# A change to a kernel

A Trainium2 kernel in raw Bass. Each change is traced through the code before it is run; then its result is given, and at the end why.

## The inputs

From the reference program:

~~~python
D_MODEL = 2048
BATCH = 1
SEQ = 256
DEPTH = 1
EPS = 1e-6
NSA_HEAD_DIM = 128
NSA_HEADS = D_MODEL // 256
NSA_KV_GROUPS = 2
NSA_HPG = NSA_HEADS // NSA_KV_GROUPS
NSA_WIDTH = NSA_HEADS * NSA_HEAD_DIM
NSA_KV_WIDTH = NSA_KV_GROUPS * NSA_HEAD_DIM
CMP_BLOCK = 32
CMP_STRIDE = 16
SLC_BLOCK = 64
SLC_TOPK = 16
WINDOW = 512
Q_BLOCK = 128
SEL_BIG = 1e6
RWKV_HEAD_DIM = 64
RWKV_HEADS = D_MODEL // 128
RWKV_WIDTH = RWKV_HEADS * RWKV_HEAD_DIM
W_RANK = 64
A_RANK = 64
G_RANK = 160
LNX_EPS = 64e-5
NSA_COLS = NSA_WIDTH + 6 * NSA_KV_WIDTH + 3 * NSA_HEADS
RWKV_COLS = 3 * RWKV_WIDTH + W_RANK + A_RANK + G_RANK
IN_COLS = NSA_COLS + RWKV_COLS
MIX_WIDTH = NSA_WIDTH + RWKV_WIDTH
MEM_TOKENS = 256
MEM_HEADS = 4
MEM_HEAD_DIM = D_MODEL // MEM_HEADS
N_GROUPS = 4
EXPERTS_PER_GROUP = 8
N_EXPERTS = N_GROUPS * EXPERTS_PER_GROUP
TOP_K_INNER = 2
EXPERT_FF = 256
kernel_name = "hymba_nsa_rwkv7_hiermoe_layer"
~~~

The reference program's inputs, by name, type and shape:

~~~text
x: float32 [1, 256, 2048]
mem: float32 [1, 256, 2048]
ln1_g: float32 [1, 2048]
w_in: float32 [1, 2048, 5944]
cmp_pos_k: float32 [1, 32, 128]
cmp_w1_k: float32 [1, 4096, 128]
cmp_w2_k: float32 [1, 128, 128]
cmp_pos_v: float32 [1, 32, 128]
cmp_w1_v: float32 [1, 4096, 128]
cmp_w2_v: float32 [1, 128, 128]
nsa_norm_g: float32 [1, 1024]
rwkv_mu: float32 [1, 3360]
rwkv_w0: float32 [1, 1024]
rwkv_w_up: float32 [1, 64, 1024]
rwkv_a0: float32 [1, 1024]
rwkv_a_up: float32 [1, 64, 1024]
rwkv_g_up: float32 [1, 160, 1024]
rwkv_k_k: float32 [1, 1024]
rwkv_k_a: float32 [1, 1024]
rwkv_r_k: float32 [1, 16, 64]
rwkv_lnx_g: float32 [1, 1024]
rwkv_lnx_b: float32 [1, 1024]
w_out: float32 [1, 2048, 2048]
ln_mem_g: float32 [1, 2048]
ln2_g: float32 [1, 2048]
wq_mem: float32 [1, 2048, 2048]
wk_mem: float32 [1, 2048, 2048]
wv_mem: float32 [1, 2048, 2048]
wo_mem: float32 [1, 2048, 2048]
ln3_g: float32 [1, 2048]
router_group_w: float32 [1, 2048, 4]
router_group_b: float32 [1, 4]
router_expert_w: float32 [1, 2048, 32]
router_expert_b: float32 [1, 32]
moe_w_gate: float32 [1, 32, 2048, 256]
moe_w_up: float32 [1, 32, 2048, 256]
moe_w_down: float32 [1, 32, 256, 2048]
lnf_g: float32 [2048]
~~~

## The kernel

This version passes the check below. Parts that the changes do not touch are left out, as marked.

~~~python
from contextlib import ExitStack
import concourse.bass as bass
from concourse import mybir
F32 = mybir.dt.float32
F32R = mybir.dt.float32r
I32 = mybir.dt.int32
ALU = mybir.AluOpType
ACT = mybir.ActivationFunctionType
AX = mybir.AxisListType
P = 128
T, D = 256, 2048
NT = T // P
NC = D // P
EPS = 1e-6
HD = 128
NH, NG = 8, 2
CMP, STRIDE = 32, 16
# ... lines 18 to 20 left out
CH = 64
# ... lines 22 to 25 left out
RW = 1024
MH, MHD = 4, 512
NGR, EPG, NE, FF = 4, 8, 32, 256
CAP = P
UC = 256
RING = 4
MRAW = 3
NPB = 6
PW = 1024
SPLITS = 3
# ... lines 36 to 38 left out
        self.sem, self.steps, self.n = sem, list(steps), 0
        self.value = {k: i + 1 for i, k in enumerate(self.steps)}
        assert len(self.value) == len(self.steps)
    def at(self, key):
        return self.sem, self.value[key]
    def mark(self, key):
        assert self.steps[self.n] == key, (self.steps[self.n], key)
        self.n += 1
        return self.sem, 1
def decoder_layer(nc, x_in, mem, ln1_g, w_in, cmp_pos_k, cmp_w1_k, cmp_w2_k, cmp_pos_v, cmp_w1_v,
# ... lines 49 to 53 left out
    with ctx:
        def sem(name):
            return ctx.enter_context(nc.semaphore(name))
        ARENA = 52992
# ... lines 58 to 61 left out
        def over(name, at, *dims, dtype=F32R):
            return nc.alloc_sbuf_tensor_at(name, [P, *dims], dtype, offset=arena_base + 4 * at)
        small_i = ctx.enter_context(nc.sbuf_tensor("small_i", [P, 128], I32))
        class Region:
            def __init__(self, start, end):
                self.at, self.end = start, end
            def take(self, *dims):
                n = 1
                for d in dims:
                    n *= d
                assert self.at + n <= self.end, (self.at, n, self.end)
                k = int(self.at >= FIXED)
                assert k or self.at + n <= FIXED
                v = arenas[k][:, self.at - k * FIXED:self.at + n - k * FIXED]
                self.at += n
                if len(dims) == 1:
                    return v
                names = "abcde"[:len(dims)]
                kw = {c: d for c, d in zip(names[1:], dims[1:])}
                return v.rearrange(f"p ({' '.join(names)}) -> p {' '.join(names)}", **kw)
        UN = NC * UC
        fixed = Region(0, FIXED)
        ring = fixed.take(RING, UN)
        hT_at = fixed.at
# ... lines 86 to 88 left out
        ident = fixed.take(P)
# ... lines 90 to 92 left out
        rms_s = fixed.take(2)
        rms_r = fixed.take(2)
        rms_p = fixed.take(2, 8)
# ... lines 96 to 106 left out
        nsa_end = r1.at
# ... lines 108 to 129 left out
        X = r1.take(2, 2, 4, CH)
        AM = r1.take(2, 4, CH)
        Ps = r1.take(2, 4, CH)
        S = r1.take(2, 2, CH)
# ... lines 134 to 136 left out
        r1.at = blk_at
# ... lines 138 to 146 left out
        keep2 = r2.at
# ... lines 148 to 169 left out
        r3 = Region(keep2, ARENA)
        r3b = Region(start, ARENA)
        xn = r3b.take(NT, D)
        assert r3b.at <= nsa_end
        x = r3.take(NT, D)
        x_end = r3.at
# ... lines 176 to 180 left out
        HU = UN // 2
        spl = [over(f"split{i}", at, 2, HU) for i, at in
               enumerate((MRAW * UN, nsa_end, nsa_end + UN))]
# ... lines 184 to 193 stand in the diff
            r5.take(*dims)
            return v
        osp = [take_over(f"down_hi_lo_{i}", 2, 512) for i in range(2)]
# ... lines 197 to 210 stand in the diff
            v = spl[i][:, part, :]
            return v if j == 2 else v.rearrange("p (c g n) -> p g c n", g=2, n=FF)
        lspl = [over(f"loop_split{i}", at, 2, HU) for i, at in
# ... lines 214 to 220 stand in the diff
        lg = r5.take(2, 36)
        gd_, ge, geq, goh = (r5.take(2, NGR) for _ in range(4))
        rmax, rtop, pg, m2, e2, w1_, w2_ = (r5.take(2) for _ in range(7))
        d8, eq8, o1, o2, c8 = (r5.take(2, EPG) for _ in range(5))
        rtmp = r5.take(2, NE)
        comb = r5.take(2, NE + EPG)
# ... lines 227 to 235 stand in the diff
            return ring[:, s, :]
        def unit_kc(s):
# ... lines 238 to 243 left out
        bank = [ctx.enter_context(nc.psum_tensor(f"bank{i}", [P, 512], F32)) for i in range(8)]
        def b2(i, n=2):
            return bank[i][:, :].rearrange("p (a b) -> p a b", a=n)
# ... lines 247 to 264 left out
        for g in range(NGRP):
            first = len(units)
# ... lines 267 to 288 left out
        moe_full = [sem(f"moe_raw_full{s}") for s in range(MRAW)]
# ... lines 290 to 297 left out
        s_out = sem("out_stored")
# ... lines 299 to 307 left out
        order = {u: n for n, u in enumerate(proj)}
# ... lines 309 to 311 left out
        pool_c = Progress(sem("pool_constants"), ["clear", "ident", "masks", "nsa", "moe"])
# ... lines 313 to 336 left out
            + [("yc", g), ("ve", g), ("out", g)]])
        pool_rw = Progress(sem("pool_rwkv"), [
# ... lines 339 to 352 stand in the diff
        HT = [(h, tt) for h in range(NH) for tt in range(NT)]
        NHT = len(HT)
# ... lines 355 to 378 left out
        dve_r = Progress(sem("dve_router"), ["h3lo", "gd", "m2", "routed", "posm", "most", "ovi"])
        act_r = Progress(sem("act_router"), ["h3hi", "ge", "e2"])
        act_hi, dve_lo = sem("moe_weights_hi"), sem("moe_weights_lo")
        pe_hu = sem("moe_half_units_read")
        BH = 6
        def half_unit(E, off):
            return off if E is None else BH * E + 4 + off
        def loads_of(E, off):
            return 1 if E is None else E + (2 if off < 4 else 1)
        pe_cm = sem("moe_weights_gathered")
        pe_hs, act_hs, dve_hs = sem("moe_gathered"), sem("moe_gathered_hi"), sem("moe_gathered_lo")
        act_th, dve_h1, dve_hid = sem("moe_tanh"), sem("moe_hidden_1"), sem("moe_hidden")
        pe_gt, dve_gt = sem("moe_onehots_transposed"), sem("moe_onehots_copied")
# ... lines 392 to 398 stand in the diff
                return pe_n.at(("n1", 7))
            if key == "mem":
# ... lines 401 to 429 left out
        def _(sp):
            def load(u):
                key, src, c0 = units[u]
# ... lines 433 to 435 left out
                dst = unit_kc(s)
                if key in ("x", "mem"):
                    src = (x_in if key == "x" else mem)[0].rearrange("(t p) d -> p t d", p=P)
# ... lines 439 to 500 left out
            for n, (_, w) in enumerate(LOOPS):
                wv_ = w.rearrange("(c p) n -> p c n", p=P)
                if n == 0:
# ... lines 504 to 506 left out
                    sp.wait_ge(*pe_n.at(("na", 3)))
                    sp.dma_start(x, x_in[0].rearrange("(t p) d -> p t d", p=P)).then_inc(s_x, 16)
                def load_looped(i, s):
                    sp.wait_ge(loop_lo, 4 * i + 2 * (NLU * n + s - 1))
                    sp.dma_start(unit_kc(s), wv_[:, :, bass.ds((2 * i + s) * UC, UC)]).then_inc(loop_full[s], 16)
                if n == 2:
# ... lines 513 to 515 left out
                    sp.dma_start(lnb, ln3_g[0].partition_broadcast(P)).then_inc(s_late, 16)
                    sp.dma_start(rw[:, :, 0:NGR], router_group_w[0].rearrange("(p c) n -> p c n", p=P)).then_inc(s_late, 16)
                    sp.dma_start(rw[:, :, NGR:], router_expert_w[0].rearrange("(p c) n -> p c n", p=P)).then_inc(s_late, 16)
                    sp.dma_start(rb[:, 0:NGR], router_group_b[0].partition_broadcast(P)).then_inc(s_late, 16)
                    sp.dma_start(rb[:, NGR:], router_expert_b[0].partition_broadcast(P)).then_inc(s_late, 16)
# ... lines 521 to 536 stand in the diff
                moe_split(BH * E)
                moe_load(gate_up, 0)
                moe_split(BH * E + 2)
                moe_load(gate_up, 1)
                moe_split(BH * E + 4)
                moe_load(down, 2)
            sp.wait_ge(pe_loop, NLT)
            for j in range(2):
                moe_load(0, j)
            for j in range(2):
# ... lines 547 to 569 stand in the diff
                key = units[u][0]
                b, s, half, c = bank[order[u] % 2], u % RING, m // NC, m % NC
                if m == 0:
# ... lines 573 to 575 left out
                    if order[u] >= 2:
                        pe.wait_ge(*act_proj.at(proj[order[u] - 2]))
# ... lines 578 to 603 left out
            def norm_transposes(name, src, nf):
                for f in range(nf):
                    tt, c4 = divmod(f, nf // 2)
                    if c4 == 0:
                        pe.wait_ge(*dve_n.at((name, "xn", tt)))
# ... lines 609 to 957 left out
            pe.wait_ge(*dve_n.at(("n3", "out", 7)))
# ... lines 959 to 963 left out
            pe.wait_ge(*dve_r.at("routed"))
# ... lines 965 to 967 left out
              .then_inc(*pe_r.mark("pos"))
# ... lines 969 to 1005 stand in the diff
                                       start=part == 0, stop=part == 1)
                    mm.then_inc(pe_sc, 1)
# ... lines 1008 to 1026 stand in the diff
                for f in range(2):
                    off = f if tail else 4 + f
                    split_ready(E, off)
                    sl = spl[(4 + off) % SPLITS]
                    for q in range(4):
                        for k, (a, b) in enumerate(PASSES):
# ... lines 1033 to 1073 stand in the diff
            A = nc.scalar.activation
            def root(name):
                act.wait_ge(*dve_n.at((name, "var")))
                A(rms_s, rms_r, ACT.Sqrt).then_inc(*act_n.mark((name, "sqrt")))
            def sumsq(name, src, n, junk):
                for tt in range(NT):
                    ins = A(junk, src[:, tt, 0:n], ACT.Square, accum_out=rms_s[:, tt:tt + 1])
                    if tt == 0:
                        act_self_(ins)
                ins.then_inc(*act_n.mark((name, "sq")))
                root(name)
            def copy_out(u):
# ... lines 1086 to 1099 left out
                else:
                    j = key[1]
                    if key[0] in ("vs", "vw"):
                        dst = vsw[:, ("vs", "vw").index(key[0])]
                    else:
                        into, at = {"q": (qT, 2 * j), "kc": (kvc, 0), "vc": (kvc, 2),
                                    "ks": (ksw, 0), "kw": (ksw, 2)}[key[0]]
                        dst = into[:, at:at + 2, :]
# ... lines 1108 to 1112 left out
            first = list(range(1, fill_of[0][0]))
# ... lines 1114 to 1296 left out
            act.wait_ge(*dve_n.at(("na", "out", 3)))
# ... lines 1298 to 1301 left out
            for f in range(8):
                tt, c4 = divmod(f, 4)
                act.wait_ge(*dve_n.at(("n2", "out", f)))
                o = (slice(None), slice(4 * c4, 4 * c4 + 4), slice(tt * P, tt * P + P))
                nc.scalar.copy(over_concat[o], hT[o]).then_inc(src_hi, 1)
            loop_weights(NLU, 1)
            loop_stream(1, out_copy=True)
            for h in range(MH):
                for tt in range(NT):
# ... lines 1311 to 1313 left out
                    A(mp[:, tt, :], bank[2 + tt][:, 0:T], ACT.Exp, bias=mst[:, tt, 1:2], scale=MHD ** -0.5,
                      accum_out=mst[:, tt, 2:3]).then_inc(*act_m.mark(("e", h, tt)))
                act.wait_ge(*pe_m.at(("t", h)))
                nc.scalar.copy(flat(mpT[:, h % 2]), bank[4][:, :]).then_inc(*act_m.mark(("t", h)))
# ... lines 1318 to 1322 left out
                    loop_weights(2 * NLU, 1)
            loop_stream(2, last=True)
# ... lines 1325 to 1353 stand in the diff
                else:
                    act.wait_ge(pe_sc, 8 * m + 2 * q - 2)
                nc.scalar.copy(osp[q % 2][:, 0, :], bank[4 + q][:, :]).then_inc(act_os, 1)
# ... lines 1357 to 1417 stand in the diff
                    else:
                        o = dst[:, tt, 0:n]
                        if order is by_partition:
# ... lines 1421 to 1429 stand in the diff
                nf = fills[name]
                for f in range(nf):
# ... lines 1432 to 1439 left out
                    ins.then_inc(*dve_n.mark((name, "out", f)))
# ... lines 1441 to 1491 left out
                V.tensor_tensor(tA, tD, tA, ALU.subtract).then_inc(*dve_rw.mark(("D", g)))
# ... lines 1493 to 1538 left out
                        V.tensor_tensor(o, o, bank[5 + 2 * i][:, :], ALU.add).then_inc(*dve_rw.mark(("X", g, lv, i)))
# ... lines 1540 to 1709 left out
            dve.wait_ge(s_late, 80)
            norm("n3", x, xn, D, gain=lnb, order=by_partition)
# ... lines 1712 to 1717 stand in the diff
            def first_only(dst, eq, w):
                n = w.shape[-1]
# ... lines 1720 to 1725 left out
            TT(gd_, lg[:, :, 0:NGR], bc(rmax.unsqueeze(2), 2, NGR), ALU.subtract).then_inc(*dve_r.mark("gd"))
# ... lines 1727 to 1740 left out
            V.tensor_reduce(m2, d8, AX.X, ALU.max).then_inc(*dve_r.mark("m2"))
# ... lines 1742 to 1758 left out
            ins.then_inc(*dve_r.mark("routed"))
            dve.wait_ge(*dve_r.at("routed"))
            dve.wait_ge(*pe_r.at("pos"))
            pg_ = posm[:, :, 0:NGR]
            link(V.scalar_tensor_tensor(out=pg_, in0=bank[3][:, 0:2 * 64].rearrange("p (a b) -> p a b", a=2)[:, :, 0:NGR],
# ... lines 1764 to 1769 stand in the diff
            dve.wait_ge(*dve_r.at("most"))
            link(TT(geq, pg_, bc(oflag.unsqueeze(1), 2, NGR), ALU.mult))
# ... lines 1772 to 1778 left out
            link(V.tensor_reduce(osum[:, 1:2], otmp4, AX.X, ALU.add))
            link(V.scalar_tensor_tensor(out=osum[:, 2:3], in0=osum[:, 0:1], scalar=-(NGR - 1.0), in1=osum[:, 1:2],
# ... lines 1781 to 1792 stand in the diff
                V.tensor_tensor(o[:, 1, :], bank[4 + q][:, :], o[:, 0, :].bitcast(F32), ALU.subtract).then_inc(dve_os, 1)
            def add(m, f):
                q, tt = divmod(f, 2)
# ... lines 1796 to 1812 stand in the diff
                V.scalar_tensor_tensor(out=hid, in0=thm, scalar=1.0, in1=bank[parity][:, 0:FF], op0=ALU.add,
                                       op1=ALU.mult).then_inc(dve_h1, 1)
# ... lines 1815 to 1866 stand in the diff
            down(last_group, 1)
            for f in range(8):
                add(last_group, f)
# ... lines 1870 to 1876 stand in the diff
            G_ = nc.gpsimd
            def select(ap, op, base, pattern, ch, fill=0.0):
# ... lines 1879 to 1881 left out
            G_.memset(tB[:, 0, 0:P], 0.0).then_inc(*pool_c.mark("clear"))
            link(G_.memset(ident, 0.0))
            link(select(ident, ALU.not_equal, 0, [[-1, P]], 1, fill=1.0))
            G_.memset(zraw, 0.0).then_inc(*pool_c.mark("ident"))
# ... lines 1886 to 1922 left out
            for g in range(NGRP):
# ... lines 1924 to 1939 left out
                for tt in range(NT):
                    pool.wait_ge(*dve_rw.at(("G", g, tt)))
# ... lines 1942 to 1945 left out
                for lv in LV[1:]:
                    pool.wait_ge(*pe_rw.at(("P", g, lv - 1)))
                    level(lv, 0, NT).then_inc(*pool_rw.mark(("AM", g, lv)))
# ... lines 1949 to 1952 left out
            G_.tensor_copy(biasw[:, 0, 0:1], biasw[:, 0, 0:1]).then_inc(*pool_c.mark("nsa"))
# ... lines 1954 to 1959 left out
            link(iota(ioti[:, 0:NGR], [[1, NGR]], base=0, channel_multiplier=0))
            link(G_.tensor_copy(kval, ioti[:, 0:NGR]))
# ... lines 1962 to 1990 stand in the diff
        "wv_mem", "wo_mem", "ln3_g", "router_group_w", "router_group_b", "router_expert_w", "router_expert_b",
# ... lines 1992 to 2011 left out
~~~

## The check

Each version is built for the chip and then run in the instruction-level simulator with its race detector on. The run must end, and the outputs must be finite and agree with the reference within bounds. A version can fail by a data race, a semaphore race, a deadlock, NaN or inf, wrong values, a read of memory that it has not written, or a refusal by the build. The simulator fills memory that was never written with NaN and refuses most reads of bytes that still belong to an earlier tile. The race detector takes semaphore waits and drains, with what follows from them, as order. Queue order serves between TensorE's matmuls and transposes, except in the row-tile case below; on another engine it does not order a compute instruction's write after an earlier compute instruction's read, whatever the distance. It also counts as data races, when nothing orders them, two engines on one PSUM bank and 32-partition quadrant, reads included; two matmuls from different row tiles of one tiling mode into one bank and quadrant; and two Pool instructions in which different Q7 cores both read or both write the same 16 partitions, the cores being counted from each operand's start partition. A wait on an engine's compute instruction covers its earlier compute instructions. Most reads of SBUF or PSUM bytes last written under another tensor's name are refused, padding included.

## Change 1, to the kernel above

~~~diff
--- before.py
+++ after.py
@@ -184,10 +184,10 @@
         assert nsa_end + 2 * UN <= keep2
         raw = over("weights_raw", 0, MRAW, UN, dtype=F32)
         h3 = (over("h3_hi", concat_at, NT, D), over("h3_lo", start, NT, D))
-        hs = (over("gathered_hi", hT_at, NC, P), over("gathered_lo", hT_at + NC * P, NC, P))
-        r5 = Region(r3.at, ARENA)
-        late = Region(nsa_end, keep2)
-        lnb, rw, rb = late.take(D), late.take(NC, 36), late.take(36)
+        hs = (over("gathered_hi", hT_at, 2, NC, P), over("gathered_lo", ARENA - UN, 2, NC, P))
+        r5 = Region(x_end, ARENA - UN)
+        lnb = Region(nsa_end, keep2).take(D)
+        rw, rb = r5.take(NC, 36), r5.take(36)
         r5.at = -(-r5.at // 8) * 8
         def take_over(name, *dims):
             v = over(name, r5.at, *dims)
@@ -197,14 +197,16 @@
         hid = r5.take(FF)
         thm = r5.take(FF)
         tTs = (take_over("hidden_hi", 2, P), take_over("hidden_lo", 2, P))
-        G = take_over("gather_onehots", NT, P)
+        G = take_over("gather_onehots", NT, 2 * P)
         Gt = take_over("scatter_onehots", NT, P)
-        wcol, wc1 = r5.take(EPG), r5.take(1)
+        wcol, wc1 = r5.take(2 * EPG), r5.take(1)
         assert r3.at <= ARENA - 2 * UN
         def raw_gu(j):
             return raw[:, j, :].rearrange("p (g c n) -> p g c n", g=2, n=FF)
-        def raw_half(j, hf):
-            if j == 2:
+        def raw_half(j, hf, tail=False):
+            if tail:
+                j = 0
+            if j == 2 or tail:
                 return raw[:, j, hf * HU:hf * HU + HU]
             return raw_gu(j)[:, :, hf * (NC // 4):hf * (NC // 4) + NC // 4, :]
         def split_half(i, part, j):
@@ -214,7 +216,6 @@
                 enumerate((2 * UN, 3 * UN, ARENA - 2 * UN, ARENA - UN))]
         over_hT, over_concat = over("act_over_hT", hT_at, NC, T), over("act_over_concat", concat_at, NC, T)
         lnf = ring[:, 0, 0:D]
-        pcol, ccol = r5.take(2, 1), r5.take(2, EPG)
         iota_r = r5.take(CAP)
         strictU = r5.take(P)
         ones = r5.take(P)
@@ -227,9 +228,9 @@
         posm = r5.take(2, NGR + 1)
         wtie = r5.take(EPG)
         otmp = r5.take(4)
-        otick = r5.take(8)
         oflag, kval, otmp4 = (r5.take(NGR) for _ in range(3))
         osum = r5.take(3)
+        junk2 = r5.take(2)
         ioti = small_i[:, 0:P]
         count_i = ctx.enter_context(nc.sbuf_tensor("visit_counts", [P, 4], I32))
         def slot(s):
@@ -339,14 +340,14 @@
             k for g in range(NGRP) for k in
             [("X0", g, 0), ("AM", g, 1, 0), ("X0", g, 1), ("AM", g, 1, 1)]
             + [("AM", g, lv) for lv in LV if lv > 1]])
-        SUMMED = {"na": 16, "n2": 32, "n3": 48}
+        SUMMED = {"na": 16, "n2": 32, "n3": 48, "nf": 56}
         squared = sem("act_squared")
         NORMS = ("n1", "nm", "na", "n2", "n3")
         fills = {k: (4 if k == "na" else 8) for k in NORMS}
         act_n = Progress(sem("act_norm"), [k for n in NORMS + ("nf",) for k in ([] if n in SUMMED else [(n, "sq")]) + [(n, "sqrt")]])
         dve_n = Progress(sem("dve_norm"), [k for n in NORMS for k in
                                            [(n, "var"), (n, "xn", 0), (n, "xn", 1)] + [(n, "out", f) for f in range(fills[n])]]
-                         + [("nf", "var"), ("nf", "out")])
+                         + [("nf", "var")] + [("nf", "out", f) for f in range(4)])
         act_mh = Progress(sem("mem_hi"), range(8))
         dve_ml = Progress(sem("mem_lo"), range(8))
         pe_n = Progress(sem("pe_norm"), [(n, f) for n in NORMS for f in range(fills[n])])
@@ -392,7 +393,7 @@
         pe_trh, act_tT, dve_tT = sem("moe_hidden_transposed"), sem("moe_hidden_hi"), sem("moe_hidden_lo")
         act_os, dve_os = sem("moe_down_hi"), sem("moe_down_lo")
         pe_sc, dve_sc = sem("moe_scattered"), sem("moe_added")
-        pool_g, pool_mc = sem("moe_gather_onehot"), sem("moe_columns")
+        onehot_g = sem("moe_gather_onehot")
         def freed(u):
             key = units[u][0]
             if key == "x":
@@ -521,16 +522,17 @@
                 with sp.Fori(int(n != 1), NLU // 2) as i:
                     for s in range(2):
                         load_looped(i, s)
-            def moe_load(expert, j):
+            def moe_load(expert, j, tail=False):
                 if j < 2:
                     for gu, src in enumerate((moe_w_gate, moe_w_up)):
                         w = src[0, bass.ds(expert, 1)].rearrange("e (p c) n -> p (e c) n", p=P)
                         sp.dma_start(raw_gu(j)[:, gu], w[:, j * (NC // 2):j * (NC // 2) + NC // 2, :])\
                             .then_inc(moe_full[j], 16)
                 else:
+                    into = 0 if tail else j
                     w = moe_w_down[0, bass.ds(expert, 1)]
-                    sp.dma_start(raw[:, j, :].rearrange("p (c n) -> p c n", n=D),
-                                 w.rearrange("e (c p) n -> p (e c) n", p=P)).then_inc(moe_full[j], 16)
+                    sp.dma_start(raw[:, into, :].rearrange("p (c n) -> p c n", n=D),
+                                 w.rearrange("e (c p) n -> p (e c) n", p=P)).then_inc(moe_full[into], 16)
             def moe_split(n):
                 sp.wait_ge(dve_lo, n)
             def moe_body(E, gate_up, down):
@@ -547,23 +549,26 @@
                 moe_split(2 + 2 * j)
                 moe_load(1, j)
             moe_load(0, 2)
-            with sp.Fori(1, NE - 1) as E:
-                moe_body(E, E + 1, E)
             sp.wait_ge(*dve_r.at("ovi"))
             nov = sp.value_load(count_i[0:1, 0:1], min_val=0, max_val=1)
             q = sp.value_load(count_i[0:1, 1:2], min_val=0, max_val=NGR - 1)
             last = sp.value_load(count_i[0:1, 2:3], min_val=0, max_val=NGR - 1)
+            with sp.Fori(1, NE - 1) as E:
+                moe_body(E, E + 1, E)
             with sp.If(nov > 0):
                 moe_body(NE - 1, q * EPG, NE - 1)
                 with sp.Fori(0, EPG - 1) as e:
                     moe_body(e + NE, q * EPG + e + 1, q * EPG + e)
-            moe_split(nov * (BH * EPG) + BH * NE - BH + 4)
-            moe_load(last * EPG + EPG - 1, 2)
+            moe_split(nov * (BH * EPG) + BH * NE - BH)
+            moe_load(last * EPG + EPG - 1, 2, tail=True)
             moe_split(nov * (BH * EPG) + BH * NE)
             sp.dma_start(lnf, lnf_g.partition_broadcast(P)).then_inc(s_late, 16)
-            sp.wait_ge(*dve_n.at(("nf", "out")))
-            sp.dma_start(out[0].rearrange("(t p) d -> p t d", p=P), x).then_inc(s_out, 16)
-            sp.wait_ge(s_out, 16)
+            for f in range(4):
+                tt, half = divmod(f, 2)
+                cs = slice(half * (D // 2), half * (D // 2) + D // 2)
+                sp.wait_ge(*dve_n.at(("nf", "out", f)))
+                sp.dma_start(out[0, tt * P:tt * P + P, cs], x[:, tt, cs]).then_inc(s_out, 16)
+            sp.wait_ge(s_out, 64)
         @block.tensor
         def _(pe):
             def project(u, m):
@@ -969,37 +974,38 @@
             for tt in range(NT):
                 mm = pe.matmul(bank[2][:, 128:128 + NGR], ones, goh[:, tt, :], start=tt == 0, stop=tt == 1)
             mm.then_inc(*pe_r.mark("cnt"))
-            def gather(n, again):
-                pe.wait_ge(pool_g, n + 1)
-                if again:
-                    pe.wait_ge(dve_gt, n)
-                for tt in range(NT):
-                    mm = pe.matmul(bank[0][:, 0:EPG], G[:, tt, :].bitcast(F32), ccol[:, tt, :],
-                                   start=tt == 0, stop=tt == 1)
+            def gather(k):
+                pe.wait_ge(onehot_g, k + 1)
+                if k:
+                    pe.wait_ge(dve_sc, 8 * (2 * k - 1))
+                for g in range(2 if k < NGR // 2 else 1):
+                    at = (2 * k + g) * EPG
+                    for tt in range(NT):
+                        mm = pe.matmul(bank[0][:, g * EPG:g * EPG + EPG], G[:, tt, g * P:g * P + P].bitcast(F32),
+                                       comb[:, tt, at:at + EPG], start=tt == 0, stop=tt == 1)
                 mm.then_inc(pe_cm, 1)
-                for f in range(4):
+                for f in range(8):
                     if f >= 2:
-                        pe.wait_ge(dve_hs, 4 * n + f - 1)
-                    for j in range(4):
-                        c = 4 * f + j
+                        pe.wait_ge(dve_hs, 8 * k + f - 1)
+                    for j in range(2):
+                        c = 2 * f + j
                         for tt in range(NT):
                             for part in range(2):
-                                mm = pe.matmul(bank[3 - f % 2][:, j * P:j * P + P], h3[part][:, tt, c * P:c * P + P],
+                                mm = pe.matmul(bank[3 - f % 2][:, j * 2 * P:j * 2 * P + 2 * P],
+                                               h3[part][:, tt, c * P:c * P + P],
                                                G[:, tt, :], start=tt + part == 0, stop=tt + part == 2)
                     mm.then_inc(pe_hs, 1)
-                pe.wait_ge(dve_hs, 4 * n + 4)
-            def onehots(n, again):
-                if again:
-                    pe.wait_ge(dve_sc, 8 * n)
+            def onehots(n, b):
                 for tt in range(NT):
-                    mm = pe.transpose(bank[3][:, tt * P:tt * P + P], G[:, tt, :].bitcast(F32), ident)
+                    g = n % 2 * P
+                    mm = pe.transpose(bank[b][:, 2 * P + tt * P:3 * P + tt * P], G[:, tt, g:g + P].bitcast(F32), ident)
                 mm.then_inc(pe_gt, 1)
-            def scatter(m):
-                for f in range(8):
-                    q, tt = divmod(f, 2)
+            def scatter(m, q):
+                for f in (2 * q, 2 * q + 1):
+                    tt = f % 2
                     if tt == 0:
                         pe.wait_ge(dve_os, 4 * m + q + 1)
-                    if f >= 2:
+                    if not isinstance(m, int) or m or f >= 2:
                         pe.wait_ge(dve_sc, 8 * m + f - 1)
                     for part in range(2):
                         mm = pe.matmul(bank[3 - f % 2][:, :], Gt[:, tt, :], osp[q % 2][:, part, :],
@@ -1008,19 +1014,21 @@
             def split_ready(E, off):
                 n = half_unit(E, off)
                 pe.wait_ge(dve_lo, n + 1)
-            def gate_up(E, off, parity):
+            def gate_up(E, off, parity, group, fresh=False):
                 split_ready(E, off)
+                if fresh:
+                    pe.wait_ge(dve_hs, 8 * (group // 2) + 2 * off + 2)
                 sl = spl[(off if E is None else 4 + off) % SPLITS]
                 for c in range(NC // 4):
                     for k, (a, b) in enumerate(PASSES):
-                        mm = pe.matmul(bank[parity][:, :], hs[a][:, NC // 4 * off + c, :],
+                        mm = pe.matmul(bank[parity][:, :], hs[a][:, group % 2, NC // 4 * off + c, :],
                                        sl[:, b, c * 2 * FF:(c + 1) * 2 * FF], start=off + c + k == 0,
                                        stop=off == 3 and c == NC // 4 - 1 and k == 2)
                 mm.then_inc(pe_hu, 1)
-            def hidden_transposes(E):
+            def hidden_transposes(E, b):
                 pe.wait_ge(dve_hid, E + 1)
                 for j in range(2):
-                    mm = pe.transpose(bank[2][:, j * P:j * P + P], hid[:, j * P:j * P + P], ident)
+                    mm = pe.transpose(bank[b][:, j * P:j * P + P], hid[:, j * P:j * P + P], ident)
                 mm.then_inc(pe_trh, 1)
             def down(E, start, stop, tail=False):
                 pe.wait_ge(dve_tT, E + 1)
@@ -1033,41 +1041,56 @@
                             mm = pe.matmul(bank[4 + q][:, :], tTs[a][:, f, :], sl[:, b, q * 512:q * 512 + 512],
                                            start=start and f + k == 0, stop=stop and f + k == 3)
                     mm.then_inc(pe_hu, 1)
-            def body(E, parity, start=False, stop=False):
-                gate_up(E, 0, parity)
-                gate_up(E, 1, parity)
-                hidden_transposes(E)
-                gate_up(E, 2, parity)
-                gate_up(E, 3, parity)
+            def body(E, parity, group, start=False, stop=False, fresh=False):
+                gate_up(E, 0, parity, group, fresh)
+                gate_up(E, 1, parity, group, fresh)
+                hidden_transposes(E, 1 - parity)
+                gate_up(E, 2, parity, group, fresh)
+                gate_up(E, 3, parity, group, fresh)
                 down(E, start, stop)
-            def bodies(n):
-                body(n * EPG, 1, start=True)
+            def first_body(n):
+                E = n * EPG
+                gate_up(E, 0, 1, n)
+                if n:
+                    scatter(n - 1, 0)
+                gate_up(E, 1, 1, n)
+                hidden_transposes(E, 0)
+                onehots(n, 0)
+                if n:
+                    scatter(n - 1, 1)
+                gate_up(E, 2, 1, n)
+                if n:
+                    scatter(n - 1, 2)
+                gate_up(E, 3, 1, n)
+                if n:
+                    scatter(n - 1, 3)
+                down(E, True, False)
+                pe.wait_ge(dve_gt, n + 1)
+            def group(n):
+                if n:
+                    if n % 2 == 0:
+                        gather(n // 2)
+                    body(n * EPG - 1, 0, n, stop=True, fresh=n % 2 == 0)
+                first_body(n)
                 with pe.Fori(0, EPG // 2 - 1) as j:
                     for k in range(2):
-                        body(n * EPG + 2 * j + 1 + k, k)
-            def group(n):
-                gather(n, True)
-                body(n * EPG - 1, 0, stop=True)
-                scatter(n - 1)
-                onehots(n, True)
-                bodies(n)
+                        body(n * EPG + 2 * j + 1 + k, k, n)
             pe.wait_ge(*dve_r.at("most"))
             pe.wait_ge(*dve_r.at("h3lo"))
-            gather(0, False)
-            for off in range(4):
-                gate_up(None, off, 0)
-            onehots(0, False)
-            bodies(0)
-            with pe.Fori(1, NGR) as n:
-                group(n)
+            gather(0)
             pe.wait_ge(*dve_r.at("ovi"))
             nov = pe.value_load(count_i[0:1, 0:1], min_val=0, max_val=1)
+            for off in range(4):
+                gate_up(None, off, 0, 0, fresh=True)
+            for n in range(NGR):
+                group(n)
             with pe.If(nov > 0):
                 group(NGR)
             last = nov * EPG + (NE - 1)
-            hidden_transposes(last)
+            hidden_transposes(last, 1)
             down(last, False, True, tail=True)
-            scatter(nov + (NGR - 1))
+            for q in range(4):
+                scatter(nov + (NGR - 1), q)
         @block.scalar
         def _(act):
             act_self_ = Chain(act, act_self)
@@ -1325,29 +1348,34 @@
             root("n3")
             act.wait_ge(*dve_n.at(("n3", "xn", 1)))
             nc.scalar.copy(h3[0][:, :, :], xn).then_inc(*act_r.mark("h3hi"))
+            def gathered(k):
+                for f in range(8):
+                    act.wait_ge(pe_hs, 8 * k + f + 1)
+                    nc.scalar.copy(hs[0][:, :, 2 * f:2 * f + 2, :],
+                                   bank[3 - f % 2][:, :].rearrange("p (c g s) -> p g c s", c=2, g=2)).then_inc(act_hs, 1)
+            def weights(E, off, tail=False):
+                n = half_unit(E, off)
+                j, hf = divmod(off + 4 * tail, 2)
+                if hf == 0 and tail:
+                    act.wait_ge(moe_full[0], 32 * (E + 1) + 16)
+                elif hf == 0:
+                    act.wait_ge(moe_full[j], (16 if j == 2 else 32) * loads_of(E, off))
+                if E is not None or off >= SPLITS:
+                    act.wait_ge(pe_hu, n + 1 - SPLITS)
+                i = (off if E is None else 4 + off) % SPLITS
+                nc.scalar.copy(split_half(i, 0, j), raw_half(j, hf, tail)).then_inc(act_hi, 1)
+            for off in range(SPLITS):
+                weights(None, off)
             act.wait_ge(*dve_r.at("gd"))
             A(ge, gd_, ACT.Exp).then_inc(*act_r.mark("ge"))
             act.wait_ge(*dve_r.at("m2"))
             A(e2, m2, ACT.Exp).then_inc(*act_r.mark("e2"))
-            def gathered(n):
-                for f in range(4):
-                    act.wait_ge(pe_hs, 4 * n + f + 1)
-                    nc.scalar.copy(hs[0][:, 4 * f:4 * f + 4, :], b2(3 - f % 2, 4)).then_inc(act_hs, 1)
-            def weights(E, off, tail=False):
-                n = half_unit(E, off)
-                j, hf = divmod(off + 4 * tail, 2)
-                if hf == 0:
-                    act.wait_ge(moe_full[j], (16 if j == 2 else 32) * loads_of(E, off + 4 * tail))
-                if E is not None or off >= SPLITS:
-                    act.wait_ge(pe_hu, n + 1 - SPLITS)
-                i = (off if E is None else 4 + off) % SPLITS
-                nc.scalar.copy(split_half(i, 0, j), raw_half(j, hf)).then_inc(act_hi, 1)
             def tanh(E, parity, done):
                 act.wait_ge(pe_hu, done)
                 A(thm, bank[parity][:, 0:FF], ACT.Tanh, scale=0.5).then_inc(act_th, 1)
-            def hidden(E):
+            def hidden(E, b):
                 act.wait_ge(pe_trh, E + 1)
-                nc.scalar.copy(tTs[0][:, :, :], b2(2, 4)[:, 0:2, :]).then_inc(act_tT, 1)
+                nc.scalar.copy(tTs[0][:, :, :], b2(b, 4)[:, 0:2, :]).then_inc(act_tT, 1)
             def down(m, q, done):
                 if q < 2:
                     act.wait_ge(pe_hu, done)
@@ -1357,61 +1385,85 @@
             def body(E, parity, first=0):
                 for off in range(first, 4):
                     weights(E, off)
-                hidden(E)
+                hidden(E, 1 - parity)
                 weights(E, 4)
                 weights(E, 5)
                 tanh(E + 1, parity, half_unit(E, 4))
-            def bodies(n, first):
-                body(n * EPG, 1, first)
+            def first_body(n):
+                E = n * EPG
+                done = half_unit(E - 1, BH)
+                weights(E, 0)
+                weights(E, 1)
+                if n:
+                    down(n - 1, 0, done)
+                weights(E, 2)
+                if n:
+                    down(n - 1, 1, done)
+                weights(E, 3)
+                if n:
+                    down(n - 1, 2, done)
+                hidden(E, 0)
+                weights(E, 4)
+                if n:
+                    down(n - 1, 3, done)
+                weights(E, 5)
+                tanh(E + 1, 1, half_unit(E, 4))
+            def group(n):
+                if n:
+                    E = n * EPG - 1
+                    if n % 2 == 0:
+                        weights(E, 0)
+                        weights(E, 1)
+                        gathered(n // 2)
+                    body(E, 0, first=0 if n % 2 else 2)
+                first_body(n)
                 with act.Fori(0, EPG // 2 - 1) as j:
                     for k in range(2):
                         body(n * EPG + 2 * j + 1 + k, k)
-            def group(n):
-                weights(n * EPG - 1, 0)
-                weights(n * EPG - 1, 1)
-                gathered(n)
-                body(n * EPG - 1, 0, first=2)
-                weights(n * EPG, 0)
-                weights(n * EPG, 1)
-                done = half_unit(n * EPG - 1, BH)
-                down(n - 1, 0, done)
-                down(n - 1, 1, done)
-                weights(n * EPG, 2)
-                down(n - 1, 2, done)
-                down(n - 1, 3, done)
-                bodies(n, 3)
             gathered(0)
-            for off in range(4):
-                weights(None, off)
-            tanh(0, 0, 4)
-            bodies(0, 0)
-            with act.Fori(1, NGR) as n:
-                group(n)
+            weights(None, 3)
             act.wait_ge(*dve_r.at("ovi"))
             nov = act.value_load(count_i[0:1, 0:1], min_val=0, max_val=1)
+            tanh(0, 0, 4)
+            for n in range(NGR):
+                group(n)
             with act.If(nov > 0):
                 group(NGR)
             last = nov * EPG + (NE - 1)
             weights(last, 0, tail=True)
-            hidden(last)
+            hidden(last, 1)
             weights(last, 1, tail=True)
-            for q in range(4):
-                down(nov + (NGR - 1), q, half_unit(last, 2))
-            act.wait_ge(dve_sc, nov * 8 + 8 * NGR)
-            sumsq("nf", x, D, slot(1)[:, 0:D])
+            A(junk2, rms_s, ACT.Sqrt)
+            last_group = nov + (NGR - 1)
+            done = half_unit(last, 2)
+            def final_squares(f0, f1):
+                for f in range(f0, f1):
+                    q, tt = divmod(f, 2)
+                    act.wait_ge(dve_sc, last_group * 8 + f + 1)
+                    A(slot(1)[:, f * 512:f * 512 + 512], x[:, tt, q * 512:q * 512 + 512], ACT.Square,
+                      accum_out=rms_p[:, tt, q:q + 1]).then_inc(squared, 1)
+            down(last_group, 0, done)
+            down(last_group, 1, done)
+            down(last_group, 2, done)
+            final_squares(0, 2)
+            down(last_group, 3, done)
+            final_squares(2, 8)
+            root("nf")
         @block.vector
         def _(dve):
             link = Chain(dve, dve_self)
             V = nc.vector
-            def norm(name, src, dst, n, gain=None, order=lambda ap: ap):
+            def rms(name, n):
                 if name in SUMMED:
                     dve.wait_ge(squared, SUMMED[name])
-                    link(V.tensor_reduce(rms_s, rms_p, AX.X, ALU.add))
+                    link(V.tensor_reduce(rms_s, rms_p[:, :, 0:4] if name == "nf" else rms_p, AX.X, ALU.add))
                 else:
                     dve.wait_ge(*act_n.at((name, "sq")))
                 V.tensor_scalar(rms_r, rms_s, 1.0 / n, EPS, ALU.mult, ALU.add).then_inc(*dve_n.mark((name, "var")))
                 dve.wait_ge(*act_n.at((name, "sqrt")))
                 link(V.reciprocal(rms_r, rms_s))
+            def norm(name, src, dst, n, gain=None, order=lambda ap: ap):
+                rms(name, n)
                 for tt in range(NT):
                     if gain is None:
                         ins = V.tensor_scalar(dst[:, tt, 0:n], src[:, tt, 0:n], rms_r[:, tt:tt + 1], None, ALU.mult)
@@ -1421,9 +1473,7 @@
                             o = o.rearrange("q (c p) -> q c p", p=P)
                         ins = V.scalar_tensor_tensor(out=o, in0=order(src[:, tt, 0:n]), scalar=rms_r[:, tt:tt + 1],
                                                      in1=order(gain), op0=ALU.mult, op1=ALU.mult)
-                    if name != "nf":
-                        ins.then_inc(*dve_n.mark((name, "xn", tt)))
-                return ins
+                    ins.then_inc(*dve_n.mark((name, "xn", tt)))
             def by_partition(ap):
                 return ap.rearrange("q (p c) -> q c p", c=NC)
             def norm_out(name, dst, gcol, then=None):
@@ -1712,6 +1762,14 @@
             norm_out("n3", hT, None)
             dve.wait_ge(*act_r.at("h3hi"))
             V.tensor_tensor(h3[1][:, :, :], xn, h3[0][:, :, :].bitcast(F32), ALU.subtract).then_inc(*dve_r.mark("h3lo"))
+            def weights(E, off, tail=False):
+                j, hf = divmod(off + 4 * tail, 2)
+                i = (off if E is None else 4 + off) % SPLITS
+                dve.wait_ge(act_hi, half_unit(E, off) + 1)
+                V.tensor_tensor(split_half(i, 1, j), raw_half(j, hf, tail), split_half(i, 0, j).bitcast(F32),
+                                ALU.subtract).then_inc(dve_lo, 1)
+            for off in range(SPLITS):
+                weights(None, off)
             dve.wait_ge(*pool_c.at("moe"))
             dve.wait_ge(*pe_r.at("logits"))
             TT = V.tensor_tensor
@@ -1764,6 +1822,11 @@
                                         scalar=1.0, in1=goh, op0=ALU.add, op1=ALU.mult))
             link(V.tensor_scalar(pg_, pg_, -1.0, None, ALU.add))
             V.tensor_copy(otmp[:, 0:2], posm[:, 0, 0:2]).then_inc(*dve_r.mark("posm"))
+            dve.wait_ge(*dve_r.at("posm"))
+            for tt in range(NT):
+                for g in range(2):
+                    ins = V.tensor_scalar(G[:, tt, g * P:g * P + P], iota_r, posm[:, tt, g:g + 1], None, ALU.is_equal)
+            ins.then_inc(onehot_g, 1)
             dve.wait_ge(*pe_r.at("cnt"))
             V.tensor_scalar(oflag, bank[2][:, 128:128 + NGR], float(CAP), None, ALU.is_gt)\
                 .then_inc(*dve_r.mark("most"))
@@ -1781,12 +1844,6 @@
                                         op0=ALU.mult, op1=ALU.add))
             link(V.tensor_scalar(osum[:, 2:3], osum[:, 2:3], NGR - 1.0, None, ALU.add))
             V.tensor_copy(count_i[:, 0:3], osum).then_inc(*dve_r.mark("ovi"))
-            def weights(E, off, tail=False):
-                j, hf = divmod(off + 4 * tail, 2)
-                i = (off if E is None else 4 + off) % SPLITS
-                dve.wait_ge(act_hi, half_unit(E, off) + 1)
-                V.tensor_tensor(split_half(i, 1, j), raw_half(j, hf), split_half(i, 0, j).bitcast(F32), ALU.subtract)\
-                    .then_inc(dve_lo, 1)
             def down(m, q):
                 dve.wait_ge(act_os, 4 * m + q + 1)
                 o = osp[q % 2]
@@ -1796,17 +1853,18 @@
                 dve.wait_ge(pe_sc, 8 * m + f + 1)
                 xs = x[:, tt, q * 512:q * 512 + 512]
                 V.tensor_tensor(xs, xs, bank[3 - f % 2][:, :], ALU.add).then_inc(dve_sc, 1)
-            def gathered(n):
-                dve.wait_ge(pe_cm, n + 1)
-                V.tensor_copy(wcol, bank[0][:, 0:EPG])
-                for f in range(4):
-                    dve.wait_ge(act_hs, 4 * n + f + 1)
-                    o = slice(4 * f, 4 * f + 4)
-                    V.tensor_tensor(hs[1][:, o, :], b2(3 - f % 2, 4), hs[0][:, o, :].bitcast(F32), ALU.subtract)\
-                        .then_inc(dve_hs, 1)
-            def onehots(n):
+            def gathered(k):
+                dve.wait_ge(pe_cm, k + 1)
+                w = 2 * EPG if k < NGR // 2 else EPG
+                V.tensor_copy(wcol[:, 0:w], bank[0][:, 0:w])
+                for f in range(8):
+                    dve.wait_ge(act_hs, 8 * k + f + 1)
+                    o = slice(2 * f, 2 * f + 2)
+                    V.tensor_tensor(hs[1][:, :, o, :], bank[3 - f % 2][:, :].rearrange("p (c g s) -> p g c s", c=2, g=2),
+                                    hs[0][:, :, o, :].bitcast(F32), ALU.subtract).then_inc(dve_hs, 1)
+            def onehots(n, b):
                 dve.wait_ge(pe_gt, n + 1)
-                V.tensor_copy(Gt[:, :, :], b2(3, 4)[:, 0:2, :]).then_inc(dve_gt, 1)
+                V.tensor_copy(Gt[:, :, :], b2(b, 4)[:, 2:4, :]).then_inc(dve_gt, 1)
             def hidden_values(E, parity, e):
                 dve.wait_ge(act_th, E + 1)
                 V.tensor_copy(wc1, wcol[:, bass.ds(e, 1)])
@@ -1815,52 +1873,69 @@
                 dve.wait_ge(dve_h1, E + 1)
                 V.scalar_tensor_tensor(out=hid, in0=hid, scalar=wc1, in1=bank[parity][:, FF:2 * FF], op0=ALU.mult,
                                        op1=ALU.mult).then_inc(dve_hid, 1)
-            def hidden(E):
+            def hidden(E, b):
                 dve.wait_ge(act_tT, E + 1)
-                V.tensor_tensor(tTs[1][:, :, :], b2(2, 4)[:, 0:2, :], tTs[0][:, :, :].bitcast(F32), ALU.subtract)\
+                V.tensor_tensor(tTs[1][:, :, :], b2(b, 4)[:, 0:2, :], tTs[0][:, :, :].bitcast(F32), ALU.subtract)\
                     .then_inc(dve_tT, 1)
             def body(E, parity, e, first=0):
                 for off in range(first, 4):
                     weights(E, off)
-                hidden(E)
+                hidden(E, 1 - parity)
                 weights(E, 4)
                 weights(E, 5)
                 hidden_values(E + 1, parity, e)
-            def bodies(n, first):
-                body(n * EPG, 1, 1, first)
+            def first_body(n):
+                E = n * EPG
+                weights(E, 0)
+                weights(E, 1)
+                if n:
+                    down(n - 1, 0)
+                weights(E, 2)
+                if n:
+                    down(n - 1, 1)
+                    add(n - 1, 0)
+                    add(n - 1, 1)
+                weights(E, 3)
+                if n:
+                    down(n - 1, 2)
+                    add(n - 1, 2)
+                    add(n - 1, 3)
+                hidden(E, 0)
+                weights(E, 4)
+                if n:
+                    down(n - 1, 3)
+                    add(n - 1, 4)
+                    add(n - 1, 5)
+                weights(E, 5)
+                if n:
+                    add(n - 1, 6)
+                    add(n - 1, 7)
+                onehots(n, 0)
+                hidden_values(E + 1, 1, n % 2 * EPG + 1)
+            def group(n):
+                if n:
+                    E = n * EPG - 1
+                    if n % 2 == 0:
+                        weights(E, 0)
+                        weights(E, 1)
+                        gathered(n // 2)
+                    body(E, 0, n % 2 * EPG, first=0 if n % 2 else 2)
+                first_body(n)
                 with dve.Fori(0, EPG // 2 - 1) as j:
                     for k in range(2):
-                        body(n * EPG + 2 * j + 1 + k, k, 2 * j + 2 + k)
-            def group(n):
-                weights(n * EPG - 1, 0)
-                weights(n * EPG - 1, 1)
-                gathered(n)
-                body(n * EPG - 1, 0, 0, first=2)
-                weights(n * EPG, 0)
-                weights(n * EPG, 1)
-                down(n - 1, 0)
-                down(n - 1, 1)
-                weights(n * EPG, 2)
-                for f in range(8):
-                    add(n - 1, f)
-                    if f in (1, 3):
-                        down(n - 1, 2 + f // 2)
-                onehots(n)
-                bodies(n, 3)
+                        body(n * EPG + 2 * j + 1 + k, k, n % 2 * EPG + 2 * j + 2 + k)
             gathered(0)
-            for off in range(4):
-                weights(None, off)
-            onehots(0)
+            weights(None, 3)
+            dve.wait_ge(*dve_r.at("ovi"))
+            nov = dve.value_load(count_i[0:1, 0:1], min_val=0, max_val=1)
             hidden_values(0, 0, 0)
-            bodies(0, 0)
-            with dve.Fori(1, NGR) as n:
+            for n in range(NGR):
                 group(n)
-            nov = dve.value_load(count_i[0:1, 0:1], min_val=0, max_val=1)
             with dve.If(nov > 0):
                 group(NGR)
             last = nov * EPG + (NE - 1)
             weights(last, 0, tail=True)
-            hidden(last)
+            hidden(last, 1)
             weights(last, 1, tail=True)
             last_group = nov + (NGR - 1)
             down(last_group, 0)
@@ -1870,7 +1945,12 @@
                 if f in (1, 3):
                     down(last_group, 2 + f // 2)
             dve.wait_ge(s_late, 96)
-            norm("nf", x, x, D, gain=lnf).then_inc(*dve_n.mark(("nf", "out")))
+            rms("nf", D)
+            for f in range(4):
+                tt, half = divmod(f, 2)
+                o = x[:, tt, half * (D // 2):half * (D // 2) + D // 2]
+                V.scalar_tensor_tensor(out=o, in0=o, scalar=rms_r[:, tt:tt + 1], in1=lnf[:, half * (D // 2):half * (D // 2) + D // 2],
+                                       op0=ALU.mult, op1=ALU.mult).then_inc(*dve_n.mark(("nf", "out", f)))
         @block.gpsimd
         def _(pool):
             link = Chain(pool, pool_self)
@@ -1962,29 +2042,16 @@
             link(G_.memset(ones, 1.0))
             link(G_.memset(strictU, 1.0))
             select(strictU, ALU.is_gt, 0, [[1, P]], -1).then_inc(*pool_c.mark("moe"))
-            pool.wait_ge(*dve_r.at("posm"))
-            def carry(k):
-                G_.tensor_tensor(otick[:, k:k + 1], ones[:, 0:1], ones[:, 0:1], ALU.mult)
-            def onehots(n):
-                if n is None:
-                    G_.tensor_copy(ccol, comb[:, :, 0:EPG])
-                    G_.tensor_copy(pcol, posm[:, :, 0:1]).then_inc(pool_mc, 1)
-                    pool.wait_ge(pool_mc, 1)
-                else:
-                    pool.wait_ge(pe_gt, n)
-                    carry(0)
-                    G_.tensor_copy(ccol, comb[:, :, bass.ds(n * EPG, EPG)])
-                    G_.tensor_copy(pcol, posm[:, :, bass.ds(n, 1)]).then_inc(pool_mc, 1)
-                    pool.wait_ge(pool_mc, n + 1)
-                    carry(1)
+            def onehots(k):
+                pool.wait_ge(pe_gt, 2 * k)
                 for tt in range(NT):
-                    ins = G_.tensor_scalar(G[:, tt, :], iota_r, pcol[:, tt, :], None, ALU.is_equal)
-                ins.then_inc(pool_g, 1)
-            onehots(None)
+                    for g in range(2 if k < NGR // 2 else 1):
+                        ins = G_.tensor_scalar(G[:, tt, g * P:g * P + P], iota_r, posm[:, tt, 2 * k + g:2 * k + g + 1],
+                                               None, ALU.is_equal)
+                ins.then_inc(onehot_g, 1)
             pool.wait_ge(*dve_r.at("ovi"))
             onehots(1)
-            with pool.Fori(1, NGR) as n:
-                onehots(n + 1)
+            onehots(2)
 _INS = ["x", "mem", "ln1_g", "w_in", "cmp_pos_k", "cmp_w1_k", "cmp_w2_k", "cmp_pos_v", "cmp_w1_v", "cmp_w2_v",
         "nsa_norm_g", "rwkv_mu", "rwkv_w0", "rwkv_w_up", "rwkv_a0", "rwkv_a_up", "rwkv_g_up", "rwkv_k_k",
         "rwkv_k_a", "rwkv_r_k", "rwkv_lnx_g", "rwkv_lnx_b", "w_out", "ln_mem_g", "ln2_g", "wq_mem", "wk_mem",
~~~

### Trace

1. Hunks in diff order.
 - Layout: `hs` doubles (hi over hT, lo at `ARENA - UN`). `r5` starts at `x_end`; `rw, rb` move into `r5`. `G` becomes `[NT, 2*P]` and `wcol` 16 wide; `pcol/ccol/otick` go and `junk2` comes. `raw_half` gains `tail`.
 - Semaphores: `SUMMED["nf"]=56`, four ("nf","out",f) steps, and `onehot_g` in place of `pool_g`/`pool_mc`.
 - SP: the tail down load goes to raw 0, the value loads are earlier, and the output is stored in quarters.
 - PE: `gather(k)` serves two groups, transposes move to bank 1-parity, one-hot transposes go to bank 0, and scatters are interleaved.
 - ACT and DVE: early `weights(None, 0..2)`, a new `first_body`, per-chunk final squares. DVE builds the first G.
 - Pool: `onehots(1)` and `onehots(2)` only.

2. Layout. `hs[0]` takes 2*16*128 = 4096 elements, the size of hT (16*256). ACT first writes it after `pe_hs >= 1`, which covers PE's router reads. `lnb` shares bytes with `spl[1]`. ACT's early split comes after `act.wait_ge(*dve_n.at(("n3", "xn", 1)))`, when `lnb` has been read, and moving `rw` out protects the logits reads. The `r5` items sum to roughly 5.3K elements. Since `r3.at <= ARENA - 2 * UN` holds with `mp` and `mpT` lying beyond `x_end`, there is room. The waits before the `rw` load (513 to 515) and the Pool constants (1954 to 1959) are left out, so whether they cover the lower addresses is not guessed.

3. Tail load. Raw 0 receives 32 loads of 32 when nov=0, that is 1024, then 16 more. ACT waits `32 * (E + 1) + 16` with E=31, which is 1040. SP waits `dve_lo >= 186`; `half_unit(30,1)` is 185, so both halves of raw 0 have been read by then. The slot is (4+0)%3 = 1 and unit 190%3 = 1, so they agree. The `lnf` load waits for 192, after the last split. These counts close.

4. One-hots. DVE writes G after waiting for its own "posm", then raises `onehot_g` to 1. Pool's `onehots(1)` waits `pe_gt >= 2`, after transposes 0 and 1. Could Pool's increment meet PE's first wait? No: `pe_gt` only rises after PE has passed `gather(0)`.

5. `gather(0)`: banks 3 and 2 alternate over f=0..7. DVE's router reads of bank 2 ended at "most", which PE awaits. From f=2, `pe.wait_ge(dve_hs, 8 * k + f - 1)` gives DVE f=0 finished, hence bank 3 free. `wcol` is read from bank 0 before any `dve_hs`; `gate_up(None, 0)` waits `dve_hs >= 2` before rewriting bank 0. For off=3 the wait is 8, covering chunks 12..15. At k=1 the wait is `dve_sc >= 8` and bank 0 was released by `dve_tT >= 15` in body 14. The bank use of gather holds.

6. `hidden_transposes(E, b)` in an ordinary body: E=1, parity 0, uses bank 1. DVE has read expert 1 there before `dve_hid`, and the next PE write to bank 1 comes in body 2, after `down(1)` waited `dve_tT`. This is ordered.

7. `first_body(0)`: E=0. PE runs `gate_up(0, 0, 1, 0)`, `gate_up(0, 1, 1, 0)`, then `hidden_transposes(E, 0)`, writing `bank[0][:, 0:256]` and raising `pe_trh` to 1. The very next call is `onehots(n, 0)`, whose body has no wait: it transposes G into `bank[b][:, 2 * P + tt * P:3 * P + tt * P]`, columns 256..511 of bank 0 on all 128 partitions.

8. Who reads bank 0 then? ACT's `hidden(E, 0)` does `act.wait_ge(pe_trh, E + 1)` and copies `b2(b, 4)[:, 0:2, :]`, columns 0..255 of bank 0. It may start as soon as `pe_trh` is 1, exactly while PE issues the two one-hot transposes. The columns are disjoint, but the Trainium skill's page on PSUM states that TensorE writing and ScalarE reading one bank and quadrant collide even at disjoint columns.

9. Does some other wait order the pair? At n=0 ACT's preceding waits are on `pe_hu`: `weights(0, 3)` is unit 7 and waits for 5, that is `gate_up(0, 0)`. That precedes the one-hot transposes, and there is no wait on `pe_gt` in ACT. In the other direction, PE meets `dve_tT` only in `down`, after the one-hot transposes. Nothing orders them.

10. For n=1: ACT's last scatter wait before `hidden` is `down(0, 2)`, `pe_sc >= 8*0 + 4 - 2 = 2`, satisfied by `scatter(0, 0)`, which stands before `onehots(1, 0)`. DVE's own read of the hidden is safe there, since `add(0, 2)` waits `pe_sc >= 3`, a matmul after the one-hots. ACT's read still is not. At n=0 DVE's `hidden` read is unordered as well, for it waits only `act_tT`. The replaced code used bank 2 for the hidden and bank 3 for the one-hots.

11. Progress in `first_body(1)`: `scatter(0, 0)` needs `dve_os` 1, given by DVE after `weights(8, 1)`; ACT `down(0, 0)` needs `pe_hu >= 52`, met by body 7. `scatter(0, 3)` needs `dve_os` 4, from DVE `down(0, 3)`, which follows ACT `down(0, 3)` after `pe_sc >= 4`. DVE's copy to `Gt` follows `add(n - 1, 7)`, so the scatters have read the old `Gt`, and PE's `dve_gt` wait stands after `down`. No cycle appears.

12. Final norm: `squared` goes 48 + 8 = 56. The junk columns f*512 fill slot 1 up to 4096, over raw 1, which was fully split earlier. `rms_p[:, :, 0:4]` has eight fresh values. `s_out` reaches 4*16 = 64. Nothing fails here.

13. Weighing: the one fault found is PE's one-hot transposes into bank 0 beside ACT's copy from the same bank. It is met on the first trip of `first_body`, and lack of order is enough for the detector on any schedule. Nothing printed fails earlier. The forecast is a data race, a PSUM bank conflict.

Verdict before the run: it fails with a data race (chance of passing: 6 in 100).

### Result

The version failed with a data race.

~~~text
PsumBankConflict: PSUM bank conflict (core 0): Activation READ(bank0) and the earlier PE WRITE(bank0) both use PSUM bank 0, partitions 0-31, and nothing orders them: the earlier instruction is PE instruction #7076 and engine Activation is only synchronized with PE instructions through #7074.
Prior Instruction I-6390 :  PE Matmult out=[dt.float32@bank0_set+384:[[512, 128], [1, 128]]] in=[dt.float32@arena_fixed_set+24576:[[25280, 128], [1, 128]], dt.float32@gather_onehots_71_set+256:[[512, 128], [1, 128]]] start_tensor_calc=True stop_tensor_calc=True is_transpose=True tile_size=(128, 128) tile_position=(0, 0)  update:S[moe_onehots_transposed]++1
Current Instruction I-9600 : ACT TensorCopy wait:S[moe_hidden_transposed]>=1 out=[dt.float32r@hidden_hi_69_set:[[256, 128], [1, 256]]] in=[dt.float32@bank0_set:[[512, 128], [1, 256]]]  update:S[moe_hidden_hi]++1
~~~

## Trying a fix

Steps 7 to 9 found this. PE #7076 is the second one-hot transpose, at `bank0_set+384`; `moe_hidden_transposed>=1` covers PE only through #7074, the second hidden transpose. The one-hots must come earlier, but after `dve_hid`, because bank 0 holds unread expert values until then.

~~~diff
--- before.py
+++ after.py
@@ -1055,6 +1055,7 @@
                     scatter(n - 1, 0)
                 gate_up(E, 1, 1, n)
+                pe.wait_ge(dve_hid, E + 1)
+                onehots(n, 0)
                 hidden_transposes(E, 0)
-                onehots(n, 0)
                 if n:
                     scatter(n - 1, 1)
~~~

`pe_trh` now covers all four transposes, so ACT's read follows them, and DVE's two reads follow ACT through `act_tT`. PE rewrites bank 0 only after `dve_gt`. The early `dve_hid` wait is the one that stood next anyway, so no cycle or count changes. The later groups, second gather and final norm have not yet been run; their counts close, which leaves a modest risk of a hidden fault. Chance of passing: 87 in 100.

The patched version passed the check.

The run bears out the new order in `first_body`: the check passed. The patch cures the fault, and the patched version was not run on a chip. It gives up the start of ACT's hidden copy before the one-hot transposes, and keeps the rest of the change. The added wait repeats the one that opens `hidden_transposes`. Standing earlier is not the only order, as "must come earlier" suggests: by the printed code, one-hot transposes placed after `down`, whose `dve_tT` wait covers both readers of the hidden, would be ordered too; that was not run. No print shows whether the `nov > 0` branch ran.

## Why change 1 failed

The deciding rule is per bank and 32-partition quadrant, so disjoint columns do not help. The check counts two engines there as a race unless something orders them, and the Trainium skill's PSUM page states the same rule for the hardware.

A chip would be exposed too: by that page the hardware does not arbitrate, raises `PSUM_COLLISION`, and colliding readers mostly get wrong data. Not run on a chip.

The trace in hindsight. Steps 7 to 9 decided it and hold; the message confirms them at n=0.

Step 2 rested partly on left-out lines: the room for `r5`, and the waits before the `rw` load and the Pool constants. The patched version keeps that layout and passes, which settles those doubts for the simulator, as it does the counts of steps 11 and 12.

The further exposures named in step 10, DVE's `hidden` read at n=0 and ACT's at n=1, were not separately reported. The repair's order covers both.

To carry over. When a change brings accesses by two engines into one PSUM bank and 32-partition quadrant, check that waits order each pair of them, reads included and whatever the columns. For a PE write and another engine's read, either a semaphore that the reader's engine waits for before the read is raised after the write, or the write waits until the reader is done.
